# A change to a kernel

A Trainium2 kernel in raw Bass. Each change is traced through the code before it is run; then its result is given, and at the end why.

## The inputs

From the reference program:

~~~python
D_MODEL = 1024
BATCH = 1
SEQ = 1024
DEPTH = 2
DEC_BATCH = 1
DEC_SEQ = 32
PAST_LEN = 512
CHUNK = 64
N_EVEN = (DEPTH + 1) // 2
N_ODD = DEPTH // 2
SSM_WIDTH = D_MODEL // 2
SSM_GROUP = 16
SSM_GROUPS = SSM_WIDTH // SSM_GROUP
SSM_STATE = 64
DT_MIN = 1e-3
DT_MAX = 1e-1
HEAD_DIM = 64
N_HEADS = (D_MODEL // 2) // HEAD_DIM
N_KV_HEADS = 2
GQ = N_HEADS // N_KV_HEADS
WINDOW = 128
WINDOW_CHUNKS = WINDOW // CHUNK
ROPE_THETA = 10000.0
EVEN_IN = SSM_WIDTH + (N_HEADS + 2 * N_KV_HEADS) * HEAD_DIM
CONV_WIDTH = 3
N_MEM = 256
X_HEADS = 4
X_HEAD_DIM = D_MODEL // X_HEADS
D_FF = 2816
EPS = 1e-6
NEG = -1e30
kernel_name = 'hybrid_s5_swa_shortconv_stream_step'
F32 = jnp.float32
~~~

The reference program's inputs, by name, type and shape:

~~~text
x_prompt: float32 [1, 1024, 1024]
x_sample: float32 [1, 32, 1024]
mem_prompt: float32 [1, 256, 1024]
cache_win_k: float32 [1, 1, 128, 2, 64]
cache_win_v: float32 [1, 1, 128, 2, 64]
state_ssm_re: float32 [1, 1, 32, 64]
state_ssm_im: float32 [1, 1, 32, 64]
state_conv_mix: float32 [1, 1, 2, 1024]
state_conv_ffn: float32 [2, 1, 2, 2816]
cache_mem_k: float32 [2, 1, 256, 4, 256]
cache_mem_v: float32 [2, 1, 256, 4, 256]
norm_mix: float32 [2, 1024]
norm_xattn: float32 [2, 1024]
norm_ffn: float32 [2, 1024]
norm_final: float32 [1024]
w_in_even: float32 [1, 1024, 1280]
w_out_even: float32 [1, 1024, 1024]
ssm_a_re: float32 [1, 32, 64]
ssm_a_im: float32 [1, 32, 64]
ssm_log_dt: float32 [1, 32, 64]
ssm_b_re: float32 [1, 32, 64, 16]
ssm_b_im: float32 [1, 32, 64, 16]
ssm_c_re: float32 [1, 32, 16, 64]
ssm_c_im: float32 [1, 32, 16, 64]
ssm_d: float32 [1, 32, 16]
w_glu: float32 [1, 512, 512]
attn_sinks: float32 [1, 8]
w_in_odd: float32 [1, 1024, 3072]
conv_mix_w: float32 [1, 3, 1024]
w_out_odd: float32 [1, 1024, 1024]
xattn_wq: float32 [2, 1024, 1024]
xattn_wkv: float32 [2, 1024, 2048]
xattn_wo: float32 [2, 1024, 1024]
ffn_w_up: float32 [2, 1024, 5632]
ffn_conv_w: float32 [2, 3, 2816]
ffn_w_down: float32 [2, 2816, 1024]
~~~

## The kernel

This version passes the check below. Parts that the changes do not touch are left out, as marked.

~~~python
from contextlib import ExitStack
import numpy as np
import concourse.bass as bass
from concourse import mybir
F32, F32R, I32 = mybir.dt.float32, mybir.dt.float32r, mybir.dt.int32
ALU = mybir.AluOpType
ACT = mybir.ActivationFunctionType
AX = mybir.AxisListType
P = 128
D, KT = 1024, 8
SEQ, DEC = 1024, 32
NCH, CW = 3, 352
# ... lines 13 to 17 left out
CK, NCK = 8, SEQ // 8
CC = NCK + 1 + DEC // CK
NEG = -1e30
BLK = 1024
# ... lines 22 to 28 left out
N0, T0 = {}, {}
# ... lines 30 to 55 left out
    def __init__(self, sem, names, before=0, start=0):
        self.sem, self.n = sem, len(names)
        self.k = {x: start + before * len(names) + i + 1 for i, x in enumerate(names)}
    def at(self, name, i=0):
        return self.sem, i * self.n + self.k[name]
# ... lines 61 to 69 left out
def build(nc, a):
    with ExitStack() as ctx:
# ... lines 72 to 81 left out
            def put(name, shape, dt=F32):
                t = place(name, shape, dt, offset=pos[0])
                pos[0] += (4 * int(np.prod(shape[1:])) + 31) // 32 * 32
                assert pos[0] <= limit, (name, pos[0] - limit)
                return t
# ... lines 87 to 94 left out
        WR = place("WR", [P, 2, BLK])
        wh_off = cursor[0]
        WH = place("WH", [P, 2, BLK], F32R)
        WL = place("WL", [P, 2, BLK], F32R)
# ... lines 99 to 112 left out
        put = region(arena, end)
# ... lines 114 to 117 left out
        WX = place("WX", [P, 2, BLK], offset=hh_off)
        WHX = put("WHX", [P, 2, BLK], F32R)
        WLX = [put("WLX0", [P, BLK], F32R), place("WLX1", [P, BLK], F32R, offset=rstd_off + 4 * TW)]
        XR = place("XR", [P, KT, TW], offset=x_end - 4 * KT * TW)
        put = region(16512, xh_off)
# ... lines 123 to 128 left out
        q_off = arena + 4 * 4 * CK * CC
        put = region(q_off, q_off + 4 * 4 * TW)
        T3 = put("T3", [P, 16, 8, 16])
        BBR, BBI = put("BBR", [P, 16, 16]), put("BBI", [P, 16, 16])
        CRD, NCID = put("CRD", [P, 16, 32]), put("NCID", [P, 16, 32])
        BR, BI = put("BR", [P, 16, 16]), put("BI", [P, 16, 16])
        KR = place("KR", [P, 512], offset=q_off + 4 * (16 * P + 2 * 256 + 2 * 512))
        put = region(end - 4128, end)
        CR, CI = put("CR", [P, 16, 16]), put("CI", [P, 16, 16])
        DD = place("DD", [16, 512], offset=end - 4128)
        AS = put("AS", [P, 17, 16])
# ... lines 140 to 147 stand in the diff
        KB = put("KB", [P, 1408])
        VB = put("VB", [P, 11, P])
        SMX = put("SMX", [P, 2, 64])
        MASK = put("MASK", [P, 3, 256])
        ROT = put("ROT", [P, P])
        vtt_off = arena + 4 * (4 * CK * CC + 4 * TW + 2 * 1408 + 2 * 64 + 3 * 256 + P)
        VTT = put("VTT", [P, TW])
        KV2 = place("KV2", [P, 512], offset=vtt_off + 2048)
        put("QS", [P, 4, P])
        put("OS", [P, 512])
        put = region(hh_off, hh_end)
        COS, SIN = put("COS", [P, TW]), put("SIN", [P, TW])
        QR = put("QR", [P, 2, TW])
        UG = place("UG", [P, 32, CC], offset=arena)
        SB = place("SB", [P, 2, 8, 256], offset=wh_off)
        PT = place("PT", [P, 8, 2, P], offset=rstd_off)
        put = region(xh_off, x_end)
        BT = put("BT", [P, 2, 16, P])
        ER, EI = put("ER", [P, 16, NCK + 1]), put("EI", [P, 16, NCK + 1])
        HR, HI = put("HR", [P, 16, CC + 1]), put("HI", [P, 16, CC + 1])
        TM = put("TM", [P, 32, P])
        CM = [place("CM0", [P, 32, P], offset=xh_off), place("CM1", [P, 32, P], offset=xh_off + 4 * 32 * P)]
        TMR = place("TMR", [P, CK, 512], offset=hh_off)
        put = region(hh_off, hh_end)
        S1, S2 = put("S1", [P, 16, NCK + DEC // CK]), put("S2", [P, 16, NCK + DEC // CK])
        GY = place("GY", [P, 4, TW], offset=hh_off)
        put = region(arena + 4 * 4 * CK * CC, end)
        GH, GL = put("GH", [P, 4, TW], F32R), put("GL", [P, 4, TW], F32R)
        put = region(arena, end)
# ... lines 177 to 185 left out
        put = region(arena + 46 * 1024, end)
        C2, RSTD2 = put("C2", [P, TW]), put("RSTD2", [P, TW])
        put = region(arena, end)
# ... lines 189 to 194 left out
        PS = ctx.enter_context(nc.psum_tensor("PS", [P, 8, 512], F32))
# ... lines 196 to 211 left out
        def gcol(e, c):
            return GF[:, e, 2 + c * CW:2 + (c + 1) * CW]
        def tapc(e, c):
            return TAPF[:, e, c * CW:(c + 1) * CW]
# ... lines 216 to 238 left out
        tile_done = sem("tile_done")
# ... lines 240 to 244 left out
        par_vec, par_pe, par_act = (sem("par_" + x) for x in ("vec", "pe", "act"))
        c_ld, b_ld, d_ld = sem("par_c_load"), sem("par_b_load"), sem("par_d_load")
        zero_out, rot_out, cm_out, tm_out = sem("zeros_out"), sem("rotations_out"), sem("cm_out"), sem("tm_out")
# ... lines 248 to 260 left out
        add = {q: sem(f"add_{q}") for q in ADDS}
# ... lines 262 to 271 left out
        ivec = Steps(sem("inp_vec"), names)
# ... lines 273 to 276 left out
        aa_vec = Steps(sem("scores_vec"), ["s0", "s1", "s2", "s3", "max", "maxs", "neg", "ds"])
# ... lines 278 to 281 left out
        ssm_ld, cm_ld = sem("ssm_loads"), sem("ssm_cm_load")
        ssm_v, ssm_copy = sem("ssm_v"), sem("ssm_v_copied")
# ... lines 284 to 295 left out
        for l in (0, 1):
# ... lines 297 to 301 left out
            xv[l] = Steps(sem(f"x{l}_vec"), ["ql0", "ql1s", "ql1a", "ql1b"] + skew([("nm", 0), ("rc", 1), ("pn", 1), ("pl", 3)], 12,
# ... lines 303 to 309 left out
            xp[l] = Steps(sem(f"x{l}_pe"), skew([("S", 0), ("T", 2)], 11, {4: "Vs", 8: "Va"}, "Vb") + ["Vc"])
# ... lines 311 to 323 left out
        for l in (0, 1):
            fv0[l] = Steps(f_sems["first_vec"], ["prompt0", "gate0", "w0", "st0", "a0", "b0", "c0", "sp0", "sm0", "hid0", "prompt1", "gate1", "lo0",
                                                 "w1", "st1", "a1", "b1", "c1", "sp1", "sm1", "hid1", "lo1"], l)
# ... lines 327 to 329 left out
            vec = (["gU2", "gx0p", "gx0", "gU3", "gC22", "gr22", "gC11", "gx1p", "gx1", "gC12", "gr12", "gC21", "gr21"]
                   + [s + str(e) for e in (0, 1) for s in ("w", "st", "a", "b", "c")] + ["sp0", "sm0", "sp1", "sm1", "vU2", "vx0", "vU3", "vC22"])
# ... lines 332 to 343 left out
        for g in range(4):
            if g:
                mixer += [f"{g}C{x}" for x in PRODUCTS] + [f"{g}V{x}" for x in PRODUCTS] + [f"{g}d{o}" for o in range(KT)]
# ... lines 347 to 356 left out
        craw = {"g": Steps(f_raw[0], ["0B", "1V", "2C", "2D", "2B", "3V"]), "v": Steps(f_raw[2], ["1C", "1D", "1B", "2V", "3C", "3D", "3B"])}
# ... lines 358 to 361 left out
            return past(fraw["c"][j + second], 16 * craw[x].k[tag])
        steps = []
        taps = [[f"{x}{e}" for x in ("w", "st", "a", "b", "c")] for e in (0, 1)]
        for g in range(4):
            if g == 0:
                early = [x + "0" for x in ("ccp", "ccs", "cqp", "cqs", "zzp", "zzq", "zzs")] + taps[0] + ["sp0", "sm0"]
                early += [x + "1" for x in ("ccp", "ccs", "cqp", "cqs", "zzp", "zzq", "zzs")] + ["w1", "st1", "a1"]
            else:
                early = ["C" + x for x in ("U2", "x0p", "x0", "U3", "C22", "r22", "C11", "x1p", "x1", "C12", "r12", "C21", "r21")]
# ... lines 371 to 377 stand in the diff
                early += ["Bm22", "BC11", "lo02", "Bx1", "lo11", "lo00", "BC12", "hid0", "lo12", "BC21", "hid1", "lo01", "lo10"]
            steps += [f"{g}{x}" for x in early]
        cv = Steps(sem("c1_vec"), steps)
        steps = []
        for g in range(4):
            if g:
                steps += [f"{g}Cs1", f"{g}Vs1"]
            steps += [f"{g}{x}" for x in (("smp0", "na0", "nb0", "smp1", "na1", "nb1", "Bs1") if g else ("smp0", "na0", "nb0", "Bs1", "smp1", "na1", "nb1"))]
            steps += [f"3hi{x}" for x in ("02", "11", "00", "12", "01", "10")] if g == 3 else [f"{g}hi0", f"{g}hi1"]
        ca = Steps(sem("c1_act"), steps)
        cz = sem("c1_zeroed")
        st_out = {q: sem(f"{q}_state_out") for q in ("f0", "c1", "f1")}
        outs = sem("outputs")
        fin, last_tile = sem("fin_y"), sem("last_tiles")
        mark = {"R": 60, "H": 62, "S": 66, "inp": KT - 1}
        block = ctx.enter_context(nc.Block())
        @block.vector
        def _(dv):
# ... lines 396 to 415 left out
            step = chain(par_vec)
# ... lines 417 to 430 left out
            R = [AS[:, k, :] for k in range(17)]
# ... lines 432 to 480 left out
            def last_adds(ph, first_tile, nxt):
                for m in range(KT + 1):
                    if m < KT:
                        dv.wait_ge(tile_done, first_tile + m)
# ... lines 485 to 543 left out
            def readout_re():
                dv.wait_ge(rot_out, 32)
# ... lines 546 to 552 left out
                mark["C"] = do(dv.tensor_scalar(T2[:], T2[:], -1.0, None, ALU.mult))
# ... lines 554 to 589 left out
                mark["P"] = do(dv.tensor_tensor(PI[:], PI[:], T3[:], ALU.add))
# ... lines 591 to 596 left out
            for j, x in enumerate(INP):
                ps = pset(j % 2)
                if x != "VT":
                    dv.wait_ge(tile_done, T0["inp"] + j + 1)
# ... lines 601 to 605 left out
                if x == "Rq3":
                    dv.wait_ge(tm_out, 16 * CK)
                if x in ("k", "q0", "q1", "q2", "q3"):
                    if x == "q1":
                        dv.wait_ge(*ivec.at("rotS_k"))
                    if x in ("q2", "q3"):
                        dv.wait_ge(*ivec.at({"q2": "rot_q0", "q3": "rot_q1"}[x]))
                    dv.tensor_tensor(tiled(QR[:, QSLOT[x], :]), ps, tiled(RSTD[:]), ALU.mult).then_inc(ivec.sem, 1)
                elif x == "v":
                    dv.tensor_tensor(tiled(VTT[:]), ps, tiled(RSTD[:]), ALU.mult).then_inc(ivec.sem, 1)
                elif x[0] == "u":
# ... lines 617 to 620 left out
                    dv.tensor_tensor(tiled(LNV[:]), ps, tiled(RSTD[:]), ALU.mult).then_inc(ivec.sem, 1)
                elif x[0] == "R":
# ... lines 623 to 625 left out
                    dv.tensor_tensor(tiled(dst), ps, tiled(SIN[:]), ALU.mult).then_inc(ivec.sem, 1)
                    dv.wait_ge(*ivec.at(y))
                    dv.tensor_tensor(qr, qr, COS[:], ALU.mult).then_inc(ivec.sem, 1)
                    dv.wait_ge(*ivec.at("cos_" + y))
                    if y == "k":
                        dv.tensor_tensor(KB[:, P:P + SEQ], LNV[:, 0:SEQ], qr[:, 0:SEQ], ALU.add).then_inc(ivec.sem, 1)
                        dv.tensor_tensor(KB[:, 1280:1312], LNV[:, S0:TW], qr[:, S0:TW], ALU.add).then_inc(ivec.sem, 1)
                    else:
                        dv.tensor_tensor(dst, dst, qr, ALU.add).then_inc(ivec.sem, 1)
                if x == "u0":
                    rotations((1, 2, 4, 8, 16, 32))
                elif x == "u1":
                    mark["E"] = rotations((64,))
                    zero_pads()
                elif x == "u2":
                    input_weights()
                elif x == "u3":
                    powers_re()
                elif x == "Rk":
                    powers_im()
                elif x == "q0":
                    readout_re()
                elif x == "q1":
# ... lines 649 to 655 stand in the diff
                    dv.tensor_tensor(SMX[0:nj, z, 32:40], SMX[0:nj, z, 16:24], SMX[0:nj, z, 24:32], ALU.add).then_inc(ab_vec.sem, 1)
                    dv.wait_ge(*ab_vec.at("sum", j))
                    dv.reciprocal(SMX[0:nj, z, 48:56], SMX[0:nj, z, 32:40]).then_inc(ab_vec.sem, 1)
                if scores:
                    if not (isinstance(k, int) and k < 2):
                        dv.wait_ge(*ab_pe.at("PTd", k - 2))
                    for b in range(4):
                        dv.wait_ge(*aa_pe.at(f"S{b}", k))
                        dv.scalar_tensor_tensor(out=SB[0:nq, s].rearrange("p (a i g) k -> p a i g k", a=2, i=2)[:, b // 2, :, b % 2, :], in0=PS[0:nq, b, :].rearrange("p (h k) -> p h k", h=2),
# ... lines 665 to 672 stand in the diff
                    dv.tensor_scalar(SMX[0:nq, s, 8:16], SMX[0:nq, s, 0:8], -1.0, None, ALU.mult).then_inc(aa_vec.sem, 1)
                    dv.tensor_tensor(SMX[0:nq, s, 40:48], col("sink", 0, 8)[0:nq], SMX[0:nq, s, 0:8], ALU.subtract).then_inc(aa_vec.sem, 1)
                if values:
                    for b, nm in ((2, "PTc"), (3, "PTd")):
                        dv.wait_ge(*ab_pe.at(nm, j))
                        dv.tensor_copy(PT[:, 2 * b:2 * b + 2, :, 0:nj],
# ... lines 679 to 688 stand in the diff
                dv.wait_ge(ssm_rot, 12 + 6 * (t0 // 4))
                for lo, w, init in ((1, NCK, None), (NCK + 2, DEC // CK, ("h0_re", "h0_im"))):
                    for t in range(t0, t0 + 4):
                        for s, h, nm in ((S1, HR, 0), (S2, HI, 1)):
                            dv.tensor_tensor_scan(h[:, t, lo:lo + w], RHO8[:, t:t + 1].to_broadcast([P, w]), s[:, t, 0 if init is None else NCK:][:, 0:w],
                                                  col(init[nm], t) if init else 0.0, ALU.mult, ALU.add).then_inc(ssm_scan, 1)
            for k in range(1, 8):
                att(k, k % 2)
                if 3 <= k < 7:
                    scans(4 * (k - 3))
            att(8, 0, nq=DEC, kind=2)
            att(9, 1, scores=False)
            dv.wait_ge(*ab_act.at("YB", 8))
            dv.wait_ge(ssm_rot, mark["S"])
# ... lines 703 to 706 left out
            def out_add(c, tile):
                m = c % KT
                dv.wait_ge(tile_done, tile)
# ... lines 710 to 713 left out
            for c in range(16):
                out_add(c, T0["outb"] + c + 1)
# ... lines 716 to 725 left out
            for c in range(16, 24):
                out_add(c, T0["outa"] + c - 15)
            last_adds("out", T0["outa"] + 9, "x0")
            def cross(l, prev, nxt):
                q, v, ac, te = f"x{l}", xv[l], xa[l], xp[l]
                t0 = T0[q]
                def take(i, j, bank, tile):
                    if j % NCH == 2:
                        dv.wait_ge(tile_done, tile)
# ... lines 735 to 750 left out
                def attend(i, more=True):
                    tile = i * 10 + (t0 + 3)
                    for k in range(12):
                        t = k
                        if t < 9:
                            nq = query_tile(t)[0]
# ... lines 757 to 759 left out
                            dv.tensor_reduce(NX[0:nq, t % 3, 1:2], PS[0:nq, t % 2, 0:NMEM], AX.X, ALU.max, negate=True).then_inc(v.sem, 1)
                        t = k - 1
                        if 0 <= t < 9:
                            nq = query_tile(t)[0]
                            dv.wait_ge(*ac.at(f"ex{t}", i))
                            dv.reciprocal(NX[0:nq, t % 3, 3:4], NX[0:nq, t % 3, 2:3]).then_inc(v.sem, 1)
                            dv.wait_ge(*v.at(f"rc{t}", i))
                            dv.tensor_scalar(PX[0:nq, t % 3, :], PX[0:nq, t % 3, :], NX[0:nq, t % 3, 3:4], None, ALU.mult).then_inc(v.sem, 1)
                        t = k - 3
                        if 0 <= t < 9:
                            nq, c0, _ = query_tile(t)
                            dv.wait_ge(*(ac if more else xal[l]).at(f"ph{t}", i))
                            dv.tensor_tensor(HL[:, :, c0:c0 + nq], PS[:, 2 + t % 2, 0:NMEM].rearrange("p (d q) -> p d q", d=2)[:, :, 0:nq],
                                             HH[:, :, c0:c0 + nq].bitcast(F32), ALU.subtract).then_inc(v.sem, 1)
# ... lines 774 to 789 left out
                def round_(i):
                    attend(i)
                    for m in range(KT):
                        if m == 2:
                            split(i + 1)
                        dv.wait_ge(tile_done, i * 10 + (t0 + 5 + m))
# ... lines 796 to 798 left out
                dv.wait_ge(tile_done, t0 + 1)
# ... lines 800 to 804 left out
                for x, c in ORDER:
                    dv.wait_ge(*{"s": (xq[l], 1), "a": (xq[l], 2), "b": (tile_done, t0 + 2)}[x])
# ... lines 807 to 814 left out
            def conv_taps(s, e, wname, width, sname, i, filled, between=None, tiles=(GF, TAPF, FWF), f=None, tag=""):
# ... lines 816 to 822 left out
                dv.wait_ge(*s.at(filled, i))
# ... lines 824 to 836 left out
            def ffn(l, nxt):
# ... lines 838 to 842 left out
                def scale(s, e, i, made):
                    dv.wait_ge(*made)
                    dv.tensor_tensor(TAPF[:, e, 0:SEQ], TAPF[:, e, 0:SEQ], RSTD[:, 0:SEQ], ALU.mult).then_inc(s.sem, 1)
                    dv.tensor_tensor(TAPF[:, e, S0:TW], SMP[:, e, :], RSTD[:, S0:TW], ALU.mult).then_inc(s.sem, 1)
# ... lines 847 to 849 left out
                def gate(e, tile):
                    dv.wait_ge(tile_done, tile)
# ... lines 852 to 858 left out
                def hid(e, tile):
                    dv.wait_ge(tile_done, tile)
# ... lines 861 to 879 left out
                def low_piece(e, c, made):
                    dv.wait_ge(*made)
                    dv.tensor_tensor(chunk(HL[:, e, :], c), tapc(e, c), chunk(HH[:, e, :], c).bitcast(F32), ALU.subtract).then_inc(v.sem, 1)
                def group(g, last=False):
                    i = g - 1
                    def op(name, out, in0, in1, how, *needs):
                        for n in needs:
                            dv.wait_ge(*n)
                        dv.tensor_tensor(out, in0, in1, how).then_inc(v.sem, 1)
# ... lines 889 to 906 left out
                    def down_add(m):
                        dv.wait_ge(*te.at(f"d{m}", i))
                        if not first:
                            dv.wait_ge(add[q], g * 8 + (m - 15))
                        dv.tensor_tensor(tiled(X[:, m, :]), tiled(X[:, m, :]), pset(m % 2), ALU.add).then_inc(add[q], 1)
# ... lines 912 to 954 left out
            def final():
                def scale(c, o):
                    if o == 0:
                        dv.wait_ge(n_rs["fin"], 2 * c + 2)
                    x = token_chunk(X[:, o, :], c)
                    dv.scalar_tensor_tensor(out=x, in0=x, scalar=col("g_fin", o), in1=chunk(RSTD, c), op0=ALU.mult, op1=ALU.mult).then_inc(fin, 1)
# ... lines 961 to 973 left out
            def conv(nxt):
# ... lines 975 to 979 left out
                def op(out, in0, in1, how, *needs):
                    for n in needs:
                        dv.wait_ge(*n)
                    dv.tensor_tensor(out, in0, in1, how).then_inc(v.sem, 1)
# ... lines 984 to 988 left out
                def scale(g, e):
                    op(TAPF[:, e, 0:SEQ], TAPF[:, e, 0:SEQ], RSTD[:, 0:SEQ], ALU.mult, ac.at(f"{g}smp{e}"), v.at(f"{g}c{e}"))
                    op(TAPF[:, e, S0:TW], SMP[:, e, :], RSTD[:, S0:TW], ALU.mult)
                def taps(g, e, filled, between=None):
                    conv_taps(v, e, "cm_w", KT, "cm_s", 0, filled, between, tiles=tiles, f=g * 2 + e, tag=str(g))
                def plain(e):
                    dv.wait_ge(tile_done, t0 + 2 * e + 1)
# ... lines 996 to 1000 left out
                    dv.wait_ge(tile_done, t0 + 2 * e + 2)
# ... lines 1002 to 1013 left out
                def first_pair(g):
                    x = f"{g}C"
                    b = banks(x)
                    op(gcol(0, 1), gcol(0, 0), b["b2"], ALU.add, te.at(x + "P6"), ac.at(x + "s1"))
                    op(GF[:, 0, 2 + 2 * CW:2 + SEQ], b["x0"][:, 0:SEQ - 2 * CW], RSTD[:, 2 * CW:SEQ], ALU.mult, te.at(x + "X0"))
                    op(samples(0), b["x0"][:, CW - DEC:CW], RSTD[:, S0:TW], ALU.mult)
                    op(gcol(1, 0), gcol(0, 0), b["b2"], ALU.add, te.at(x + "P7"))
                    op(gcol(1, 1), gcol(1, 0), b["b3"], ALU.subtract, v.at(x + "U3"))
                    op(gcol(1, 1), gcol(1, 1), chunk(RSTD, 1), ALU.mult, v.at(x + "C22"))
                    op(gcol(0, 0), b["b1"], chunk(RSTD, 0), ALU.mult, te.at(x + "P2"))
# ... lines 1024 to 1029 left out
                def down_add(g, m):
                    dv.wait_ge(*te.at(f"{g}d{m}"))
                    if g > 1:
                        dv.wait_ge(add[q], g * 8 + (m - 15))
                    dv.tensor_tensor(tiled(X[:, m, :]), tiled(X[:, m, :]), pset(m % 2), ALU.add).then_inc(add[q], 1)
                def second_pair(g):
                    x = f"{g}V"
                    b = banks(x)
                    op(tapc(0, 1), tapc(0, 0), b["b2"], ALU.add, te.at(x + "P6"), ac.at(x + "s1"))
                    op(GF[:, 0, 2 + 2 * CW:2 + SEQ], b["x0"][:, 0:SEQ - 2 * CW], GF[:, 0, 2 + 2 * CW:2 + SEQ], ALU.mult, te.at(x + "X0"), v.at(f"{g}cqs1"))
                    op(samples(0), b["x0"][:, CW - DEC:CW], samples(0), ALU.mult)
                    op(tapc(1, 0), tapc(0, 0), b["b2"], ALU.add, te.at(x + "P7"))
                    op(tapc(1, 1), tapc(1, 0), b["b3"], ALU.subtract, v.at(x + "U3"))
                    op(gcol(1, 1), tapc(1, 1), gcol(1, 1), ALU.mult, v.at(x + "C22"))
                    op(gcol(0, 0), b["b1"], gcol(0, 0), ALU.mult, te.at(x + "P2"))
                    op(GF[:, 1, 2 + 2 * CW:2 + SEQ], b["x1"][:, 0:SEQ - 2 * CW], GF[:, 1, 2 + 2 * CW:2 + SEQ], ALU.mult, te.at(x + "X1"))
                    op(samples(1), b["x1"][:, CW - DEC:CW], samples(1), ALU.mult)
                    op(tapc(0, 1), tapc(0, 1), b["b3"], ALU.subtract, te.at(x + "P3"))
                    op(gcol(0, 1), tapc(0, 1), gcol(0, 1), ALU.mult, v.at(x + "C12"))
                    def last_piece(k):
                        if k == 0:
                            op(tapc(1, 0), tapc(1, 0), b["b4"], ALU.add, te.at(x + "P4"))
                            op(gcol(1, 0), tapc(1, 0), gcol(1, 0), ALU.mult, v.at(x + "C21"))
                        else:
                            down_add(g, 0)
                    taps(g, 0, f"{g}Vm12", last_piece)
                def low(g, e, made):
                    dv.wait_ge(*made)
                    dv.tensor_tensor(HL[:, e, :], TAPF[:, e, 0:TW], HH[:, e, :].bitcast(F32), ALU.subtract).then_inc(v.sem, 1)
                def low_piece(e, c, made):
                    dv.wait_ge(*made)
                    dv.tensor_tensor(chunk(HL[:, e, :], c), tapc(e, c), chunk(HH[:, e, :], c).bitcast(F32), ALU.subtract).then_inc(v.sem, 1)
# ... lines 1062 to 1082 stand in the diff
                        low_piece(0, 2, ac.at("3hi02"))
                    op(tapc(1, 2), b["x1"], tapc(1, 2), ALU.mult, te.at(x + "X1"))
                    if g == 3:
                        low_piece(1, 1, ac.at("3hi11"))
                        low_piece(0, 0, ac.at("3hi00"))
                    op(gcol(0, 1), gcol(0, 1), b["b3"], ALU.subtract, te.at(x + "P3"))
                    op(tapc(0, 1), gcol(0, 1), tapc(0, 1), ALU.mult, v.at(x + "C12"))
                    if g == 3:
                        low_piece(1, 2, ac.at("3hi12"))
                    op(gcol(1, 0), gcol(1, 0), b["b4"], ALU.add, te.at(x + "P4"))
                    op(tapc(1, 0), gcol(1, 0), tapc(1, 0), ALU.mult, v.at(x + "C21"))
# ... lines 1094 to 1101 left out
                taps(0, 0, "0zzs0")
                scale(0, 0)
# ... lines 1104 to 1113 left out
            ffn(0, "c1")
            conv("x1")
            cross(1, "c1", "f1")
# ... lines 1117 to 1119 left out
        def _(pe):
# ... lines 1121 to 1124 left out
            def tile_a(n, s, pset_i, kt=KT, lhs=None, H=XH, L=XL, wait_lo=True, split=None, rest=None):
# ... lines 1126 to 1136 left out
                mm.then_inc(tile_done, 1)
            def block_b(n, s, marks, H=HH, L=HL, k0=0):
                pe.wait_ge(w_lo, n + 1)
                for o in range(4):
# ... lines 1141 to 1148 left out
                    mm.then_inc(tile_done, 1)
            def norm_total(q, chunks):
                if chunks[0] == 0:
                    pe.wait_ge(n_sum[q], mark.get(q, KT))
# ... lines 1153 to 1159 left out
            def impulses():
                pe.wait_ge(par_vec, mark["P"])
# ... lines 1162 to 1166 left out
            def transposes():
                for ri in range(2):
                    for tq in range(4):
                        b = 6 + tq % 2
                        if 4 * ri + tq >= 2:
                            pe.wait_ge(par_act, 4 * ri + tq - 1)
# ... lines 1173 to 1175 left out
            def quad(part, q, first=False):
                for s in range(4):
# ... lines 1178 to 1196 left out
                    mm.then_inc(tile_done, 1)
# ... lines 1198 to 1205 left out
            for j, x in enumerate(INP):
# ... lines 1207 to 1211 left out
                if x == "VT":
                    pe.wait_ge(*ivec.at("v"))
# ... lines 1214 to 1217 left out
                    mm.then_inc(tile_done, 1)
                elif x[0] == "R":
                    pe.wait_ge(*ivec.at(x[1:]))
# ... lines 1221 to 1224 left out
                    mm.then_inc(tile_done, 1)
# ... lines 1226 to 1230 left out
            def read_out(g):
# ... lines 1232 to 1234 left out
                pe.matmul(o, CM[1][:, g, :], HI[:, t, 0:CC], start=False, stop=True).then_inc(ssm_y, 1)
# ... lines 1236 to 1251 left out
            def att(k, s, nq=P, values=True, scores=True, vb=None, pair=None):
                j, z, nj = k - 1, 1 - s, P if scores else DEC
                if scores:
                    if k:
                        pe.wait_ge(*aa_vec.at("s3", j))
                    else:
                        pe.wait_ge(*ivec.at("rot_q3"))
                        pe.wait_ge(zeroed, mark["Z"])
# ... lines 1260 to 1275 left out
                if not scores:
                    pe.wait_ge(ssm_rot, mark["H"])
# ... lines 1278 to 1308 left out
            def values(k):
# ... lines 1310 to 1312 left out
            pe.wait_ge(par_vec, mark["K"])
            transposes()
            pe.wait_ge(par_act, 8)
            pe.wait_ge(ug_in, 128)
            for x in ("sin_q2", "sin_q3"):
                pe.wait_ge(*ivec.at(x))
            att(0, 0, values=False)
            for t in range(16):
                for ri in range(2):
                    k = 2 * t + ri
                    if k >= 4:
                        pe.wait_ge(ssm_copy_i if ri else ssm_copy, t - 1)
# ... lines 1325 to 1327 left out
                    mm.then_inc(ssm_v, 1)
            pe.wait_ge(ssm_copy, 16)
# ... lines 1330 to 1344 left out
            for b in range(4):
                pe.wait_ge(*glu_vec.at(f"bl{2 * (b // 2) + 1}"))
                block_b(n + b, b % 2, [(add["out"], max(4 * b + o - 1, 1)) if 4 * b + o >= 2 else (ssm_act, 32) for o in range(4)],
                        H=XH if b >= 2 else HH, L=XL if b >= 2 else HL, k0=2 * (b // 2))
# ... lines 1349 to 1361 left out
            for b in range(4):
                pe.wait_ge(*glu_vec.at(f"lo{2 * (b // 2) + 1}"))
                block_b(n + b, b % 2, [(add["out"], 16 + 4 * b + o - 1) if 4 * b + o >= 2 else glu_act.at(f"sig{2 + o}") for o in range(4)],
                        H=XH, L=XL, k0=4 + 2 * (b // 2))
            def down_tile(s, o, ps, ready=None):
# ... lines 1367 to 1373 left out
                mm.then_inc(tile_done, 1)
            def cross(l):
# ... lines 1376 to 1385 left out
                def half_chunk(i, h):
# ... lines 1387 to 1395 left out
                    if h % 2:
                        mm.then_inc(tile_done if j % NCH == 2 else xc[l], 1)
                def attend(i, more=True):
# ... lines 1399 to 1404 left out
                    for k in range(11):
                        t = k
                        if t < 9:
                            nq, c0, st = query_tile(t)
# ... lines 1409 to 1423 left out
                        if 0 <= t < 9:
                            nq = query_tile(t)[0]
# ... lines 1426 to 1450 left out
                def first_output(nb, c):
# ... lines 1452 to 1456 left out
                    if c == 2:
                        mm.then_inc(tile_done, 1)
                def queries(nb):
                    for s in (0, 1):
                        pe.wait_ge(w_lo, nb + (s + 1))
                        pe.wait_ge(add["out" if l == 0 else "c1"], 31 + s)
# ... lines 1463 to 1465 left out
                    for x, c in ORDER:
# ... lines 1467 to 1471 left out
                        mm.then_inc(tile_done if x == "b" else xq[l], 1)
# ... lines 1473 to 1509 left out
            def ffn(l):
# ... lines 1511 to 1536 left out
                def group(g):
                    i = g - 1
                    first = isinstance(g, int) and g == 1
                    def pair(x, banks):
                        for name, op, bank, start, stop in (("P1", "A11", "b1", True, True), ("P5", "S1", "b3", True, True), ("P6", "S2", "b2", True, True),
# ... lines 1542 to 1544 left out
                            if x == "g":
                                if first:
# ... lines 1547 to 1550 left out
                                    if name in ("P5", "P6", "P7", "P4"):
                                        pe.wait_ge(*past(ft_lo[l], {"P5": 4, "P6": 5, "P7": 6, "P4": 8}[name]))
                                elif name in ("P1", "P6", "X0", "X1"):
                                    pe.wait_ge(*v.at({"P1": "vU3", "P6": "vx0", "X0": "vx1", "X1": "vC21"}[name], i - 1))
# ... lines 1555 to 1561 left out
                            if name == "P2":
                                pe.wait_ge(*ac.at(x + "s1", i))
                            if name == "P3":
                                pe.wait_ge(*v.at(x + "C22", i))
# ... lines 1566 to 1594 left out
            def tail_down(nb, q, base, first, second, bank, third, fourth):
# ... lines 1596 to 1614 left out
                piece(0, 1, 0, False).then_inc(tile_done, 1)
                piece(1, 1, 0, False).then_inc(tile_done, 1)
# ... lines 1617 to 1656 left out
            def conv():
# ... lines 1658 to 1683 left out
                def pair(x, free):
                    def at(name):
                        if name in free:
                            pe.wait_ge(*free[name])
                        if x == "0B" and name in ("P5", "P6", "P7", "P4"):
                            pe.wait_ge(*past(ft_lo["c"], {"P5": 4, "P6": 5, "P7": 6, "P4": 8}[name]))
# ... lines 1690 to 1700 left out
                    pe.wait_ge(*ac.at(x + "s1"))
# ... lines 1702 to 1704 left out
                    pe.wait_ge(*v.at(x + "C22"))
# ... lines 1706 to 1738 left out
        def _(sp):
# ... lines 1740 to 1758 left out
            for ri in range(2):
                for q in range(2):
                    sp.dma_start(pair_rows(ri, q, 1 - q), a["zeros"][0:64].rearrange("p (t m) -> p t m", t=16)).then_inc(zero_out, 16)
            for j in range(CK - 1):
                r = 16 * (7 - j)
                sp.dma_start(a["tm"][0:r, j, :], a["zeros"][0:r, 0:512]).then_inc(zero_out, 16)
# ... lines 1765 to 1769 left out
            def ffn_stream(l, skipped):
# ... lines 1771 to 1777 left out
                def group(g, more):
# ... lines 1779 to 1783 left out
                    sp.dma_start(LNV[:, 0:BLK], block(g, 1)).then_inc(raw[2][0], 16)
# ... lines 1785 to 1790 left out
                    sp.dma_start(LNV[:, 0:BLK], block(g, 3)).then_inc(raw[2][0], 16)
# ... lines 1792 to 1800 left out
            def mixer_stream():
                n, r, lo = N0["c1"], N0["c1"] + KV_LATER + PAIRED, flo["c"]
# ... lines 1803 to 1805 left out
                def load(x, half, block):
                    buf = (WR[:, half, :] if x == "g" else LNV[:, 0:BLK] if half == 0 else RA[:])
# ... lines 1808 to 1814 left out
                for g in (1, 2, 3):
                    b = 8 * g - 2
                    x, y = MIXER_SLOTS[f"{g}C"], MIXER_SLOTS[f"{g}V"]
# ... lines 1818 to 1824 left out
                    load(y, 0, b + 3)
                    load(y, 1, b + 6)
                    sp.wait_ge(*lo.at(f"{g}CS4"))
                    load(x, 0, b + 1)
                    load(x, 1, b + 2)
                    sp.wait_ge(*lo.at(f"{g}D1"))
                    load(x, 0, b + 4)
                    sp.wait_ge(*lo.at(f"{g}D3"))
                    load(x, 1, b + 7)
                sp.wait_ge(*lo.at("3VS4"))
# ... lines 1835 to 1856 stand in the diff
            for p in range(3, 8):
                sp.wait_ge(k2_done, p - 2)
                kv_load(p)
            sp.wait_ge(ssm_rot, mark["R"])
            sp.dma_start(CM[1][:].rearrange("p g m -> p (g m)"), a["cm"][:, 1]).then_inc(cm_ld, 16)
            sp.wait_ge(k2_done, 8)
            for m in range(KT):
                sp.dma_start(X[:, m, :], a["x"][:, m, :]).then_inc(x_back, 16)
            stream(N0["outb"] + 2, N0["outb"] + 4)
            sp.wait_ge(ssm_act, 32)
            for j in range(CK):
                sp.dma_start(a["yj"].rearrange("g c j k -> j c g k")[j], UG[16 * j:16 * j + 16, :, :]).then_inc(y_out, 16)
            sp.wait_ge(y_out, 16 * CK)
            sp.dma_start(UJ[:].rearrange("p t j c -> p t (j c)"), a["yj"].rearrange("(t g) c j k -> (g c) t (j k)", g=8)).then_inc(y_in, 16)
            stream(N0["outb"] + 4, N0["f0"] + 4)
# ... lines 1872 to 1881 left out
        def _(pool):
# ... lines 1883 to 1910 left out
            pool.wait_ge(ssm_copy, 16)
            pool.wait_ge(ssm_copy_i, 16)
            for t, lo, w, so in parts:
                hr, hi = HR[:, t, lo:lo + w], HI[:, t, lo:lo + w]
                er, ei = ER[:, t, 1:w + 1], EI[:, t, 1:w + 1]
                s1, s2 = S1[:, t, so:so + w], S2[:, t, so:so + w]
# ... lines 1917 to 1922 left out
            for x, (t, lo, w, so) in enumerate(parts[1:] + parts[:1]):
                pool.wait_ge(ssm_scan, 2 + 16 * min(x + 1, 4))
                hr, hi = HR[:, t, lo:lo + w], HI[:, t, lo:lo + w]
                er, ei = ER[:, t, 1:w + 1], EI[:, t, 1:w + 1]
                s1, s2 = S1[:, t, so:so + w], S2[:, t, so:so + w]
# ... lines 1928 to 1953 left out
            def ffn_blocks(l):
# ... lines 1955 to 2015 left out
                for k0, k1 in ((0, 3), (3, 4)):
                    src = LNV[:].rearrange("p (k c) -> p k c", k=3) if k0 == 0 else RA[:, 0:CW].unsqueeze(1)
                    pool.tensor_tensor(XL[:, k0:k1, CW:2 * CW], src, XH[:, k0:k1, CW:2 * CW].bitcast(F32), ALU.subtract).then_inc(ft_lo[l][0], 1)
# ... lines 2019 to 2024 left out
            def mixer_blocks():
# ... lines 2026 to 2076 left out
                for k0, k1 in ((0, 3), (3, 4)):
                    src = LNV[:].rearrange("p (k c) -> p k c", k=3) if k0 == 0 else RA[:, 0:CW].unsqueeze(1)
                    pool.tensor_tensor(XL[:, k0:k1, CW:2 * CW], src, XH[:, k0:k1, CW:2 * CW].bitcast(F32), ALU.subtract).then_inc(ft_lo["c"][0], 1)
# ... lines 2080 to 2118 left out
        def _(act):
# ... lines 2120 to 2122 left out
            def step(n, s, tiles):
                act.wait_ge(tile_done, tiles)
                hi_block(n + 2, s)
            def norm_tile(q, m, x_final):
                act.wait_ge(*x_final)
                if q == "inp":
                    act.activation(SQN[:, m, :], XR[:, m, :], ACT.Square).then_inc(n_act[q].sem, 1)
                    act.activation(XH[:, m, :], XR[:, m, :], ACT.Copy, scale=col(GAIN[q], m)).then_inc(n_act[q].sem, 1)
# ... lines 2131 to 2135 left out
                if q != "fin":
                    act.activation(XH[:, m, :], X[:, m, :], ACT.Copy, scale=col(GAIN[q], m)).then_inc(n_act[q].sem, 1)
            def rstd(q):
                for c in range(NCH):
                    act.wait_ge(n_tot[q], c + 1)
                    act.activation(chunk(LNV[:], c), PS[:, 6 + c % 2, 0:CW], ACT.Ln, bias=EPSC[:], scale=1.0 / D).then_inc(n_rs[q], 1)
                act.wait_ge(n_rs[q], 3)
                for c in range(NCH):
                    act.activation(chunk(RSTD[:], c), chunk(LNV[:], c), ACT.Exp, scale=-0.5).then_inc(n_rs[q], 1)
# ... lines 2145 to 2151 left out
            def kv_block(part, q, s):
                act.wait_ge(tile_done, q * 4 + (s + 1))
# ... lines 2154 to 2164 left out
            def input_powers():
                act.wait_ge(tile_done, T0["outb"])
                for k in range(8):
                    act.wait_ge(par_pe, k + 1)
                    act.activation(BT[:, k // 4, 4 * (k % 4):4 * (k % 4) + 4, :].rearrange("p t c -> p (t c)"),
                                   PS[:, 6 + k % 2, :], ACT.Copy).then_inc(par_act, 1)
# ... lines 2171 to 2174 left out
            for t, nm in ((CR, "c_re"), (CI, "c_im")):
                act.dma_start(t[:], a[nm]).then_inc(c_ld, 16)
# ... lines 2177 to 2194 left out
            for t, nm in ((BR, "b_re"), (BI, "b_im")):
                act.dma_start(t[:], a[nm]).then_inc(b_ld, 16)
# ... lines 2197 to 2201 left out
            for j, x in enumerate(INP):
# ... lines 2203 to 2208 left out
                if x == "VT":
                    s = j % 2
                    act.wait_ge(tile_done, T0["inp"] + j + 1)
                    act.wait_ge(zeroed, mark["Z"])
                    act.activation(VB[:, 1:9, :].rearrange("p (b s) c -> p b (s c)", b=2), PS[:, 3 * s:3 * s + 2, :], ACT.Copy).then_inc(iact.sem, 1)
                    act.activation(VB[0:DEC, 10, :], PS[0:DEC, 3 * s + 2, 0:P], ACT.Copy).then_inc(iact.sem, 1)
                if x == "u3":
                    act.wait_ge(par_vec, mark["E"])
                    for d, t in ((a["er"], ERP), (a["ei"], EIP)):
                        act.dma_start(d, t[:]).then_inc(rot_out, 16)
# ... lines 2219 to 2222 left out
                if x == "Rq0":
                    act.wait_ge(par_vec, mark["C"])
                    act.dma_start(DD[:], a["d_diag"]).then_inc(d_ld, 16)
                    for ri, t in enumerate((T1, T2)):
                        for h in range(2):
                            act.dma_start(pair_rows(ri, h, h), t[64 * h:64 * h + 64].rearrange("p t j h -> p t (j h)")).then_inc(cm_out, 16)
                if x == "q3":
                    act.wait_ge(par_vec, mark["K"])
                    for i in range(CK):
                        r = 16 * (7 - i)
                        act.dma_start(a["tm"][r:P, i, :], KR[0:P - r, :]).then_inc(tm_out, 16)
                if x[0] == "u":
                    t = int(x[1])
                    act.wait_ge(*ivec.at(x))
                    act.activation(UJ[:, t, :, 0:NCK], LNV[:, 0:SEQ].rearrange("p (c j) -> p j c", j=CK), ACT.Copy).then_inc(iact.sem, 1)
                    act.activation(UJ[:, t, :, NCK + 1:CC], LNV[:, S0:TW].rearrange("p (c j) -> p j c", j=CK), ACT.Copy).then_inc(iact.sem, 1)
# ... lines 2239 to 2241 left out
                if x == "q1":
                    act.wait_ge(*ivec.at("rotS_k"))
# ... lines 2244 to 2260 left out
            def att(k, s, nq=P, values=True, scores=True):
                j, z, nj = k - 1, 1 - s, P if scores else DEC
                if values:
                    for b, nm in enumerate(("PTa", "PTb")):
                        act.wait_ge(*ab_pe.at(nm, j))
                        act.activation(PT[:, 2 * b:2 * b + 2, :, 0:nj], PS[:, 4 + b, :].rearrange("p (h k q) -> p h k q", h=2, k=2)[:, :, :, 0:nj],
                                       ACT.Copy).then_inc(ab_act.sem, 1)
                if scores:
                    act.wait_ge(*aa_vec.at("ds", k))
                    for h in range(8):
                        act.activation(SB[0:nq, s, h, :], SB[0:nq, s, h, :], ACT.Exp, bias=SMX[0:nq, s, 8 + h:9 + h],
                                       accum_out=SMX[0:nq, s, 16 + h:17 + h]).then_inc(aa_act.sem, 1)
                    act.activation(SMX[0:nq, s, 24:32], SMX[0:nq, s, 40:48], ACT.Exp).then_inc(aa_act.sem, 1)
                if values:
                    act.wait_ge(*ab_pe.at("PV", j))
                    act.nop(nofuse=True)
                    act.activation(Q[:, :, S0:TW] if not scores else queries(j), PS[:, 6, 0:4 * nj].rearrange("p (j q) -> p j q", j=4),
                                   ACT.Copy).then_inc(ab_act.sem, 1)
                if scores:
                    if k:
                        kv_evac(k - 1)
                    act.wait_ge(*ab_vec.at("rec", k))
                    for h in range(8):
                        act.activation(SB[0:nq, s, h, :], SB[0:nq, s, h, :], ACT.Copy, scale=SMX[0:nq, s, 48 + h:49 + h]).then_inc(ab_act.sem, 1)
            input_powers()
            for k in range(1, 32, 2):
                act.wait_ge(ssm_v, k + 1)
                act.activation(HI[:, k // 2, 1:CC + 1], PS[:, 4 + k % 4, 0:CC], ACT.Copy).then_inc(ssm_copy_i, 1)
# ... lines 2289 to 2296 left out
            for g in range(32):
                act.wait_ge(ssm_y, 1 + g)
                act.activation(UG[:, g, :], PS[:, g % 8, 0:CC], ACT.Copy).then_inc(ssm_act, 1)
                if g in (11, 19):
                    j = (g - 11) // 8
                    act.wait_ge(*ab_act.at("YB", 8))
                    act.wait_ge(ssm_rot, mark["S"])
# ... lines 2304 to 2324 left out
            for o in range(4):
                act.wait_ge(tile_done, T0["glu"] + o + 1)
# ... lines 2327 to 2333 left out
            def last_norm(ph, n, t, nxt, whole=None):
                for b in range(2):
                    for m in range(4 * b, 4 * b + 4):
                        if whole and m == 6:
                            act.wait_ge(tile_done, whole)
# ... lines 2339 to 2345 left out
            def cross(l, nxt):
# ... lines 2347 to 2365 left out
                def attend(i, more=True):
# ... lines 2367 to 2370 left out
                    for k in range(11):
                        t = k
                        if t < 9:
                            nq = query_tile(t)[0]
                            act.wait_ge(*v.at(f"nm{t}", i))
                            if t >= 3:
                                act.wait_ge(*te.at(f"T{t - 3}", i))
                            act.activation(PX[0:nq, t % 3, :], PS[0:nq, t % 2, 0:NMEM], ACT.Exp, bias=NX[0:nq, t % 3, 1:2], scale=1.0,
                                           accum_out=NX[0:nq, t % 3, 2:3]).then_inc(ac.sem, 1)
                        t = k - 2
                        if 0 <= t < 9:
                            nq, c0, _ = query_tile(t)
# ... lines 2383 to 2416 left out
            def ffn(l, nxt):
# ... lines 2418 to 2428 left out
                def high_piece(e, c, made):
                    act.wait_ge(*made)
                    act.activation(chunk(HH[:, e, :], c), tapc(e, c), ACT.Copy).then_inc(ac.sem, 1)
# ... lines 2432 to 2442 left out
                for j, h, c in ((2, 0, 1), (0, 0, 0), (1, 4, 1)):
                    for k in range(4):
                        act.activation(TR[:, j, k, :], chunk(X[:, h + k, :], c), ACT.Copy, scale=col(GAIN[q], h + k)).then_inc(ft_hi[l][0], 1)
# ... lines 2446 to 2512 left out
                act.wait_ge(*ac.at("nb1", 9))
# ... lines 2514 to 2519 left out
            def final():
                def root(c):
                    act.wait_ge(n_tot["fin"], c + 1)
                    act.activation(chunk(LNV[:], c), PS[:, 6 + c % 2, 0:CW], ACT.Ln, bias=EPSC[:], scale=1.0 / D).then_inc(n_rs["fin"], 1)
                    act.wait_ge(n_rs["fin"], 2 * c + 1)
                    act.activation(chunk(RSTD[:], c), chunk(LNV[:], c), ACT.Exp, scale=-0.5).then_inc(n_rs["fin"], 1)
# ... lines 2526 to 2563 left out
                    act.activation(out, PS[:, BANKS[MIXER_BANKS[x]]["b1"], 0:CW], ACT.Copy).then_inc(ac.sem, 1)
# ... lines 2565 to 2698 left out
    def put(name, x):
        c, n = COLS[name]
        cols[:, c:c + n] = x.reshape(P, n)
    for nm, key in (("mix", "norm_mix"), ("x", "norm_xattn"), ("f", "norm_ffn")):
# ... lines 2703 to 2711 left out
    for nm, key in (("a_re", "ssm_a_re"), ("a_im", "ssm_a_im"), ("log_dt", "ssm_log_dt")):
# ... lines 2713 to 2784 left out
~~~

## The check

Each version is built for the chip and then run in the instruction-level simulator with its race detector on. The run must end, and the outputs must be finite and agree with the reference within bounds. A version can fail by a data race, a semaphore race, a deadlock, NaN or inf, wrong values, a read of memory that it has not written, or a refusal by the build. The simulator fills memory that was never written with NaN and refuses most reads of bytes that still belong to an earlier tile. The race detector takes semaphore waits and drains, with what follows from them, as order. Queue order serves between TensorE's matmuls and transposes, except in the row-tile case below; on another engine it does not order a compute instruction's write after an earlier compute instruction's read, whatever the distance. It also counts as data races, when nothing orders them, two engines on one PSUM bank and 32-partition quadrant, reads included; two matmuls from different row tiles of one tiling mode into one bank and quadrant; and two Pool instructions in which different Q7 cores both read or both write the same 16 partitions, the cores being counted from each operand's start partition. A wait on an engine's compute instruction covers its earlier compute instructions. Most reads of SBUF or PSUM bytes last written under another tensor's name are refused, padding included.

## Change 1, to the kernel above

~~~diff
--- before.py
+++ after.py
@@ -140,8 +140,9 @@
         ASI = put("ASI", [P, 16], I32)
         AR = put("AR", [P, 16, 9])
         put = region(16512, xh_off)
+        later = [put(f"WK{x}", [P, BLK]) for x in range(2, 6)]
         MR2 = put("MR2", [P, KT, NMEM])
-        WK = [put(f"WK{x}", [P, BLK]) for x in range(6)]
+        WK = [put(f"WK{x}", [P, BLK]) for x in range(2)] + later
         put = region(arena, end)
         UJ = put("UJ", [P, 4, CK, CC])
         Q = put("Q", [P, 4, TW])
@@ -371,7 +372,7 @@
                 early += ["cqp0", "cqs0", "cqp1", "cqs1"]
                 early += ["V" + x for x in ("U2", "x0p", "x0", "U3", "C22", "m22", "C11", "x1p", "x1", "C12", "m12")] + ["w0", "st0", "a0", "VC21", "Vm21", "b0", "c0"]
                 early += ["w1", "st1", "a1"]
-            early += ["b1", "c1"] + (["sp0", "sm0"] if g else []) + ["sp1", "sm1", "BU2", "Bx0", "BU3", "BC22"]
+            early += ["b1", "c1", "sp0", "sm0", "sp1", "sm1", "BU2", "BU3", "BC22", "Bx0"] if g else ["BU2", "b1", "c1", "BU3", "BC22", "Bx0", "sp1", "sm1"]
             if g < 3:
                 early += ["Bm22", "BC11", "Bx1", "BC12", "hid0", "BC21", "hid1", "lo0", "lo1"]
             else:
@@ -649,7 +650,7 @@
                     readout_im()
                 elif x == "Rq0":
                     impulse_rows()
-            def att(k, s, nq=P, kind=1, values=True, scores=True):
+            def att(k, s, nq=P, kind=1, values=True, scores=True, between=None):
                 j, z, nj = k - 1, 1 - s, P if scores else DEC
                 if values:
                     dv.wait_ge(*aa_act.at("esink", j))
@@ -665,8 +666,12 @@
                                                 scalar=0.125, in1=MASK[0:nq, kind, :].unsqueeze(1).to_broadcast([nq, 2, 256]),
                                                 op0=ALU.mult, op1=ALU.add).then_inc(aa_vec.sem, 1)
                 if scores:
+                    if between:
+                        between(0, 12)
                     dv.wait_ge(*aa_vec.at("s3", k))
                     dv.tensor_reduce(SMX[0:nq, s, 0:8], SB[0:nq, s], AX.X, ALU.max).then_inc(aa_vec.sem, 1)
+                    if between:
+                        between(12, 20)
                     dv.wait_ge(*aa_vec.at("max", k))
                     dv.tensor_tensor(SMX[0:nq, s, 0:8], SMX[0:nq, s, 0:8], col("sink", 0, 8)[0:nq], ALU.max).then_inc(aa_vec.sem, 1)
                     dv.wait_ge(*aa_vec.at("maxs", k))
@@ -679,10 +684,12 @@
                                        PS[:, 2 + b, :].rearrange("p (h k q) -> p h k q", h=2, k=2)[:, :, :, 0:nj]).then_inc(ab_vec.sem, 1)
             dv.memset(HR[:, :, 0], 0.0).then_inc(ssm_scan, 1)
             dv.memset(HI[:, :, 0], 0.0).then_inc(ssm_scan, 1)
-            att(0, 0, kind=0, values=False)
-            for k in range(0, 32, 2):
-                dv.wait_ge(ssm_v, k + 1)
-                dv.tensor_copy(HR[:, k // 2, 1:CC + 1], PS[:, 4 + k % 4, 0:CC]).then_inc(ssm_copy, 1)
+            def real_copies(k0, k1):
+                for k in range(k0, k1, 2):
+                    dv.wait_ge(ssm_v, k + 1)
+                    dv.tensor_copy(HR[:, k // 2, 1:CC + 1], PS[:, 4 + k % 4, 0:CC]).then_inc(ssm_copy, 1)
+            att(0, 0, kind=0, values=False, between=real_copies)
+            real_copies(20, 32)
             dv.wait_ge(ssm_ld, 48)
             dv.tensor_copy(TM[:].rearrange("p g (j h) -> p j g h", j=CK), TMR[:].rearrange("p j (g h) -> p j g h", g=32)).then_inc(tm_made, 1)
             def scans(t0):
@@ -1062,21 +1069,25 @@
                 def third_pair(g, filled):
                     x = f"{g}B"
                     b = banks(x)
+                    def first_sum():
+                        op(gcol(0, 1), gcol(0, 0), b["b2"], ALU.add, te.at(x + "P6"), ac.at(x + "s1"))
                     if g:
-                        taps(g, 1, filled, lambda k: down_add(g, 1 + k))
+                        down_add(g, 1)
+                        taps(g, 1, filled, lambda k: down_add(g, 2 + k))
+                        down_add(g, 4)
                         scale(g, 0)
-                        for m in range(3, 6):
-                            down_add(g, m)
+                        down_add(g, 5)
                         scale(g, 1)
-                        for m in (6, 7):
-                            down_add(g, m)
+                        down_add(g, 6)
+                        down_add(g, 7)
+                        first_sum()
                     else:
-                        taps(g, 1, filled)
-                        scale(g, 1)
-                    op(gcol(0, 1), gcol(0, 0), b["b2"], ALU.add, te.at(x + "P6"), ac.at(x + "s1"))
-                    op(tapc(0, 2), b["x0"], tapc(0, 2), ALU.mult, te.at(x + "X0"), v.at(f"{g}sm0"))
+                        taps(g, 1, filled, lambda k: None if k else first_sum())
                     op(gcol(1, 0), gcol(0, 0), b["b2"], ALU.add, te.at(x + "P7"), v.at(f"{g}c1"))
                     op(gcol(1, 1), gcol(1, 0), b["b3"], ALU.subtract, v.at(x + "U3"))
+                    op(tapc(0, 2), b["x0"], tapc(0, 2), ALU.mult, te.at(x + "X0"), v.at(f"{g}sm0"))
+                    if g == 0:
+                        scale(g, 1)
                     op(tapc(1, 1), gcol(1, 1), tapc(1, 1), ALU.mult, v.at(x + "C22"), ac.at(f"{g}nb1"))
                     op(tapc(0, 0), b["b1"], tapc(0, 0), ALU.mult, te.at(x + "P2"))
                     if g == 3:
@@ -1835,22 +1846,23 @@
                 for s in (0, 1):
                     sp.dma_start(WR[:, s, :], a["w"][r + 30 + s]).then_inc(w_raw[s], 16)
             stream(N0["inp"] + 2, N0["outb"] + 2)
-            sp.wait_ge(tile_done, T0["outb"])
-            sp.wait_ge(rot_out, 32)
-            for t, nm in ((TMR, "tm"), (ER, "er"), (EI, "ei")):
-                if nm == "tm":
-                    sp.wait_ge(*ivec.at("rot_q3"))
-                    sp.wait_ge(par_vec, mark["C"])
-                    sp.wait_ge(tm_out, 16 * CK)
-                    sp.wait_ge(zero_out, 16 * 11)
-                sp.dma_start(t[:], a[nm]).then_inc(ssm_ld, 16)
-            sp.wait_ge(par_act, 8)
-            sp.wait_ge(cm_out, 64)
             def kv_load(p):
                 for b in range(2):
                     sp.dma_start(WK[2 * (p % 3) + b][:], a["w"][KV_LATER + 2 * p + b]).then_inc(k2_ld[p % 3], 16)
+            sp.wait_ge(rot_out, 32)
+            sp.wait_ge(par_vec, mark["C"])
+            sp.wait_ge(cm_out, 64)
             sp.dma_start(MR2[:], a["memT"]).then_inc(m2_ld, 16)
-            for p in range(3):
+            kv_load(0)
+            sp.wait_ge(tile_done, T0["outb"])
+            for t, nm in ((ER, "er"), (EI, "ei")):
+                sp.dma_start(t[:], a[nm]).then_inc(ssm_ld, 16)
+            sp.wait_ge(*ivec.at("rot_q3"))
+            sp.wait_ge(tm_out, 16 * CK)
+            sp.wait_ge(zero_out, 16 * 11)
+            sp.dma_start(TMR[:], a["tm"]).then_inc(ssm_ld, 16)
+            sp.wait_ge(par_act, 8)
+            for p in (1, 2):
                 kv_load(p)
             sp.wait_ge(ssm_v, 32)
             sp.dma_start(CM[0][:].rearrange("p g m -> p (g m)"), a["cm"][:, 0]).then_inc(cm_ld, 16)
~~~

### Trace

1. The hunks in order.
 - Placement: `WK2`..`WK5` now come first at 16512, then `MR2`, then `WK0`, `WK1`.
 - Step list of `c1_vec`: the tail of each group is reordered, differently for g = 0 and g > 0.
 - `att` on VectorE gains `between`, called before and after the "max" reduction.
 - `att(0)` interleaves the copies of PSUM banks 4 and 6 into `HR` (`ssm_copy`).
 - `third_pair`: `down_add`, `first_sum`, Bx0 and `scale` move.
 - SP queue: `MR2` and pair 0 load earlier; `er`, `ei` load before `tm`.

2. Placement in bytes. `MR2` is 8·256·4 = 8192 and each `WK` is 4096. The old order put `MR2` at 16512..24704 and the six `WK` at 24704..49280. The new order puts `WK2`..`WK5` at 16512..32896, `MR2` at 32896..41088, and `WK0`, `WK1` at 41088..49280. The end is unchanged, so space is no issue.

3. Does the early load of `MR2` and `WK0/1` hit live parameter data? The tensors in lines 123 to 128 are left out. The waits are `rot_out` 32 (ERP and EIP read out), `par_vec` at `mark["C"]`, and `cm_out` 64. The last is four DMAs of 16: two tensors `T1`, `T2` by two halves. `T1` and `T2` are [P,16,8,16], 8192 bytes each, 16384 together, which matches the span 32896..49280. The load into 16512..32896 keeps its wait on `par_act` 8, after the transposes, and 16384 bytes there would fit the two row tensors. The sizes and waits fit, but the exact offsets are unseen. Nothing printed contradicts the placement.

4. Pair indices: `kv_load(0)` uses `WK[0]`, `WK[1]`; pairs 1 and 2 use `WK[2]`..`WK[5]`, the `later` list in order. `k2_ld[0]` gets 32 from pair 0 and the loop `for p in (1, 2)` supplies the others. No increment is lost.

5. Can SP stall in a cycle? The new early waits are met by ScalarE at "u3" and "Rq0" and VectorE at `mark["C"]`, both in the input phase. The stream up to `N0["outb"] + 2` was issued before them, and the old code also waited for these before its later streams. The zero DMAs stand earlier in the SP code. No cycle shows.

6. `ssm_ld` still totals 48 and VectorE waits for 48. Swapping the order of three DMAs under one semaphore matters only to a wait below 48; none is printed. `TMR` lies at `hh_off`, over COS, SIN and QR, and keeps `rot_q3`, `tm_out`, `zero_out`, with `mark["C"]` already waited on by the same queue. Closed.

7. `real_copies`: `between(0, 12)` does k = 0,2,..,10; `between(12, 20)` does 12..18; the tail does 20..30. That is 6 + 4 + 6 = 16 increments of `ssm_copy`, matching `pe.wait_ge(ssm_copy, 16)`. Each reads bank 4 + k % 4, so 4 or 6, after `ssm_v` k + 1. ScalarE takes the odd k in banks 5 and 7.

8. Does copying before "max" deadlock? TensorE runs `att(0, 0, values=False)` first, whose scores feed s0..s3, then enters the t loop. At k = 4 it needs `ssm_copy` 1, supplied by k = 0. For the odd stream ScalarE runs its `HI` copies straight after `input_powers()`. Nothing printed in that TensorE loop needs "max" of tile 0. The `aa_vec` order is unchanged, because the copies increment another semaphore. Closed.

9. `third_pair` for g > 0. Down adds before: 1,2 in the taps, then 3,4,5, 6,7. After: 1, then 2,3 in the taps, 4, 5, 6, 7. They stay ascending, so `add[q]` counts agree. Steps issued: b1, c1, sp0, sm0, sp1, sm1, BU2, BU3, BC22, Bx0, Bm22, exactly the new list. Bm22 waits for BC22, which is after sp1, so its read of `tapc(1, 1)` is covered.

10. `third_pair` for g = 0. Where does `between(0)` fall? The list for `second_pair` has a0, VC21, Vm21, b0, c0, and `last_piece(0)` makes VC21 and Vm21, so it falls between a and b. Hence a1, BU2, b1, c1, then BU3, BC22, Bx0, sp1, sm1, Bm22. This matches the new list name for name, so no count is shifted.

11. `first_sum` early at g = 0: it writes `gcol(0, 1)` from `gcol(0, 0)` and bank b2, with waits on P6 and "0Bs1". ScalarE's "Bs1" itself writes `gcol(0, 0)`; its wait on the earlier taps of e = 0 is left out. `gcol(1, 0)` still waits for "0c1", so the taps of e = 1 have finished reading GF[1]. No fault is established here.

12. Reads of `TAPF[:, 1]` at g = 0. `scale(0, 1)` issues sp1: `op(TAPF[:, e, 0:SEQ], TAPF[:, e, 0:SEQ], RSTD[:, 0:SEQ], ...)`, which writes columns 0..1023 of e = 1. Then sm1 writes columns S0 to TW. Then `op(tapc(1, 1), gcol(1, 1), tapc(1, 1), ALU.mult, v.at(x + "C22"), ac.at(f"{g}nb1"))` reads columns 352..703, which sp1 has just written, and writes them back.

13. Is sp1 complete by then? With BC22 at count n, Bx0 is n+1, sp1 n+2, sm1 n+3 and Bm22 n+4. The wait on BC22 demands only n. In the old order sp1 and sm1 came before BU2, Bx0, BU3 and BC22, so waiting for BC22 covered them. That cover is gone for g = 0. The Trainium skill's page on VectorE's perf modes says the DRAIN does not make a same-engine read-after-write safe; it also measures that one intervening op removed the staleness, and sm1 does intervene. The check, however, takes order from semaphores and drains.

14. Could `ac.at("0nb1")` supply the order? ScalarE's g = 0 order is smp0, na0, nb0, Bs1, smp1, na1, nb1. smp1 precedes sp1, since sp1 waits for it. na1 or nb1 would cover sp1 only by waiting on sp1 or sm1, directly or through another engine. Their bodies are left out; no printed line has them do so. sp1 waits for "0smp1" and "0c1", neither later than sp1. The printed waits leave the pair sp1 → Bm22 unordered.

15. Neighbours: BC22's product into `gcol(1, 1)` is covered by its own wait. Bx0 waits for sm0, and the product on `tapc(0, 0)` is then covered through that. The product on `tapc(1, 2)` follows te X1, which gives no printed cover of sp1 and sm1 either, though the first unordered access is Bm22.

16. Weighing: step names, loads, copies and down adds are consistent. The one fault found is the moved `scale(g, 1)` at g = 0, after the step whose count Bm22 waits on. It gives a data race on `TAPF[:, 1, 352:704]` unless the unseen "nb1" follows sm1. The forecast is a data race, with that reservation.

Verdict before the run: it fails with a data race (chance of passing: 42 in 100).

### Result

The version failed with a data race.

~~~text
RaceCondition: Single-core race (core 0)
READ(TAPF_152) without proper synchronization with prior op WRITE(TAPF_152) which is DVE instruction #1306, but this READ is only synchronized with DVE instructions through #1304.
Prior Instruction I-2310 : DVE TensorTensor wait:S[c1_vec]>=27 out=[dt.float32@TAPF_152_set+1058:[[2116, 128], [1, 1024]]] in=[dt.float32@TAPF_152_set+1058:[[2116, 128], [1, 1024]], dt.float32@RSTD_57_set:[[1056, 128], [1, 1024]]] op=AluOpType.mult  update:S[c1_vec]++1
Current Instruction I-2314 : DVE TensorTensor wait:S[c1_act]>=7 out=[dt.float32@TAPF_152_set+1410:[[2116, 128], [1, 352]]] in=[dt.float32@GF_151_set+1414:[[2120, 128], [1, 352]], dt.float32@TAPF_152_set+1410:[[2116, 128], [1, 352]]] op=AluOpType.mult  update:S[c1_vec]++1
~~~

## Trying a fix

Steps 12 to 14 found this. The prior write #1306 is sp1 on `TAPF[:, 1, 0:1024]`; the read is Bm22's, waiting for `c1_act` 7 (nb1), with cover only through #1304, BC22. At g = 0, Bm22 must wait for sm1, which also covers Bx1's chunk.

~~~diff
--- before.py
+++ after.py
@@ -1089,5 +1089,5 @@
                     if g == 0:
                         scale(g, 1)
-                    op(tapc(1, 1), gcol(1, 1), tapc(1, 1), ALU.mult, v.at(x + "C22"), ac.at(f"{g}nb1"))
+                    op(tapc(1, 1), gcol(1, 1), tapc(1, 1), ALU.mult, v.at(x + "C22" if g else "0sm1"), ac.at(f"{g}nb1"))
                     op(tapc(0, 0), b["b1"], tapc(0, 0), ALU.mult, te.at(x + "P2"))
                     if g == 3:
~~~

At g = 0 the count of "0sm1" lies after BC22, Bx0 and sp1, so one wait covers the product's inputs and the later accesses to `tapc(1, 2)` and `tapc(1, 0)`. Later groups keep BC22, which already follows sm1. VectorE waits for its own earlier step, so no cycle and no changed count arises. The remaining risk is a hidden fault at the early `first_sum`, the moved down adds or the left-out bodies. Chance of passing: 84 in 100.

The patched version passed the check.

The run confirms the wait on sm1: the check passes with the step list and the moved `scale(g, 1)` kept, and the patched version was not run on a chip. The patch cures the fault. Bm22 alone needs only sp1; the wait on sm1 also covers `tapc(1, 2)`, whose last columns sm1 writes, without a second wait. No other printed place needs mending.

## Why change 1 failed

The rule that decides the case is the check's: queue order on VectorE is not order. The old order put sp1 and sm1 before BC22, so the wait for BC22 covered them too. At g = 0 the new order puts them after it, and Bm22 reads what sp1 wrote with no wait that reaches sp1.

The Trainium skill's VectorE page also denies that DRAIN makes such a read safe, but measured that one intervening op removed the staleness, and sm1 intervenes here. Harm on a chip is therefore unclear (not run).

The trace in hindsight. The forecast was right. Step 13 decided it: waiting for BC22 "demands only n" while sp1 stands at n+2. Step 14 left open whether "0nb1" follows sm1, its body being left out; the message settles that it orders nothing past #1304. Step 3 rested on left-out lines for the offsets and the shapes of `T1` and `T2`, and step 11 for what "Bs1" writes. The patched version, which differs only in one wait, passed, which settles those doubts for the simulator. The further exposure of `tapc(1, 2)` in step 15 was not reached in the failing version; in the patched version the wait on sm1 comes before it.

To carry over. When VectorE steps are moved past a step whose semaphore count a later instruction waits on, recount whether that wait still reaches every earlier write the instruction reads, even on the same engine.
